# A change to a kernel

A Trainium2 kernel in raw Bass. Each change is traced through the code before it is run; then its result is given, and at the end why.

## The inputs

From the reference program:

~~~python
D_MODEL = 1024
BATCH = 1
SEQ = 256
DEPTH = 2
HEAD_DIM = 64
N_HEADS_A = D_MODEL // (2 * HEAD_DIM)
N_HEADS_B = D_MODEL // (2 * HEAD_DIM)
N_KV_B = N_HEADS_B // 4
N_HEADS_C = D_MODEL // HEAD_DIM
WINDOW_B = 128
DILATION_PAIRS = ((128, 1), (512, 4), (2048, 16))
BLOCK = 128
D_FF = 4 * D_MODEL
EPS = 1e-6
EVEN_IN_WIDTH = 3 * N_HEADS_A * HEAD_DIM + N_HEADS_B * HEAD_DIM + 2 * N_KV_B * HEAD_DIM
EVEN_MIX_WIDTH = (N_HEADS_A + N_HEADS_B) * HEAD_DIM
ODD_IN_WIDTH = 3 * N_HEADS_C * HEAD_DIM + N_HEADS_C
ODD_MIX_WIDTH = N_HEADS_C * HEAD_DIM
N_MIXERS = 2
N_ML_LAYERS = (DEPTH + 1) // 2
N_NSA_LAYERS = DEPTH // 2
RMS_EPS = 1e-6
LN_EPS = 1e-6
NEG_INF = -1e30
ML_INNER = 2 * D_MODEL
ML_HEADS = 4
ML_DH = ML_INNER // ML_HEADS
ML_CONV = 4
ML_QKV_BLK = 4
ML_NBLK = ML_INNER // ML_QKV_BLK
ML_CHUNK = 64
NSA_HEADS = 16
NSA_GROUPS = 4
NSA_HPG = NSA_HEADS // NSA_GROUPS
NSA_DK = 64
NSA_DV = 64
NSA_INNER = NSA_HEADS * NSA_DV
ROPE_DIM = NSA_DK // 4
CMP_BLOCK = 32
def setup_inputs(seed=0):
    out = dict(first_inputs(seed))
    for name, value in second_inputs(seed + 1).items():
        if name != "x":
            out[name + "_2"] = value
    return out
def setup_inputs(seed=0):
    import zlib
    import numpy as np
    out = dict(_drawn_inputs(seed))
    spreads = {}
    factors = {'g_mix': 3.781,
     'a_q_gain': 8.0,
     'a_k_gain': 8.0,
     'b_q_gain': 8.0,
     'b_k_gain': 8.0,
     'c_q_gain': 8.0,
     'c_k_gain': 8.0,
     'ml_norm_2': 3.593,
     'ml_conv_b_2': 3.734,
     'ml_ln_w_2': 8.0,
     'ml_skip_2': 8.0,
     'nsa_norm_2': 8.0,
     'nsa_b_gate_2': 29.739,
     'nsa_cmp_pe_2': 8.0,
     'final_norm_2': 25.84,
     'b_sinks': 38.913}
    for name, (base, spread) in spreads.items():
        noise = np.random.default_rng([zlib.crc32(name.encode()), seed]).standard_normal(out[name].shape)
        drawn = base * np.exp(spread * noise) if base else spread * noise
        out[name] = __import__('jax').numpy.asarray(drawn.astype(out[name].dtype))
    for name, factor in factors.items():
        out[name] = (out[name] * factor).astype(out[name].dtype)
    return out
~~~

## The kernel

This version passes the check below. Parts that the changes do not touch are left out, as marked.

~~~python
from contextlib import ExitStack, contextmanager
import numpy as np
import concourse.bass as bass
from concourse import mybir
F32 = mybir.dt.float32
F32R = mybir.dt.float32r
ALU = mybir.AluOpType
ACT = mybir.ActivationFunctionType
AX = mybir.AxisListType
P = 128
S = 256
TT = S // P
D = 1024
KT = D // P
DH = 64
# ... lines 16 to 18 left out
HEADS = 16
# ... lines 20 to 29 left out
WIDE = 2 * CW
WIDE_KT = KT // 2
# ... lines 32 to 36 left out
FIRST = {}
# ... lines 38 to 55 left out
    at, out = 0, {}
# ... lines 57 to 60 left out
def build(nc, x, chunks, small_in, const_in, even_in, nsa_in, fnorm_in, out):
    ctx = ExitStack()
    open_stages = []
    def sem(name):
        handle = nc.alloc_semaphore(name=name)
        if open_stages:
            open_stages[-1].append(handle)
        return handle
# ... lines 69 to 76 left out
    def sb(stack, name, shape, dt=F32):
        return stack.enter_context(nc.sbuf_tensor(name, shape, dt))
# ... lines 79 to 89 left out
    banks = ctx.enter_context(nc.psum_tensor("bank", [P, 8, 512], F32))
    bank = [banks[:, i, :] for i in range(8)]
# ... lines 92 to 95 left out
    ident, upper, ones = cn("ident"), cn("upper"), cn("ones")
# ... lines 97 to 107 left out
    def round_chunk(act, c, lap, slot, first_lap=False):
# ... lines 109 to 111 left out
        act.activation(w_hi[slot][:, :], raw[slot][:, :], ACT.Copy).then_inc(hi_ready, 1)
    def rest_chunk(dve, c, slot):
        dve.wait_ge(hi_ready, c + 1)
        dve.tensor_tensor(w_lo[slot][:, :], raw[slot][:, :], w_hi[slot][:, :].bitcast(F32),
                          ALU.subtract).then_inc(lo_ready, 1)
# ... lines 117 to 140 left out
    def token_tile(pe, slot, t, dst, y_hi, y_lo, k0=0, start=True, stop=True, ready=None):
        rows = slice(t * P, t * P + P)
# ... lines 143 to 157 left out
    class Norm:
# ... lines 159 to 165 left out
        def act(self, act):
# ... lines 167 to 169 left out
            for k in range(KT):
                if k % 2 == 0:
                    act.wait_ge(self.turned, k // 2 + 1)
                act.activation(self.h_hi[:, k, :], bank[4 + k // 2][:, (k % 2) * S:(k % 2) * S + S],
                               ACT.Copy, scale=self.gain[:, k:k + 1]).then_inc(self.hi_ready, 1)
        def dve(self, dve):
# ... lines 176 to 183 left out
            for k in range(KT):
                if k % 2 == 0:
                    dve.wait_ge(self.hi_ready, k + 2)
                dve.scalar_tensor_tensor(self.h_lo[:, k, :], bank[4 + k // 2][:, (k % 2) * S:(k % 2) * S + S],
                                         self.gain[:, k:k + 1], self.h_hi[:, k, :].bitcast(F32),
                                         ALU.mult, ALU.subtract).then_inc(self.h_lo_ready, 1)
        def pe(self, pe):
            pe.wait_ge(self.diag_ready, TT)
            for k in range(KT):
                for t in range(TT):
                    at = (k % 2) * S + t * P
                    last = pe.matmul(bank[4 + k // 2][:, at:at + P], xres[:, t, k * P:(k + 1) * P],
                                     self.diag[:, t, :], start=True, stop=True)
                if k % 2 == 1:
                    last.then_inc(self.turned, 1)
# ... lines 199 to 201 left out
    def out_stage(name, c0, y_hi, y_lo):
        n_chunks = D // CW
        with stage() as tmp:
            squares = sb(tmp, f"{name}_squares", [P, KT, CW])
            flag = sb(tmp, f"{name}_flag", [P, 1])
            added = sem(f"{name}_added")
# ... lines 208 to 212 left out
            def _(act):
                load_sqrt(act, flag)
                for n in range(n_chunks):
                    round_for(act, c0 + n)
                    act.wait_ge(added, n + 1)
# ... lines 218 to 227 left out
            def _(dve):
                for n in range(n_chunks):
# ... lines 230 to 233 left out
                    dve.tensor_tensor(res, bank[c % RING][:, :].rearrange("p (t n) -> p t n", t=TT), res,
                                      ALU.add).then_inc(added, 1)
# ... lines 236 to 398 left out
    def attention_stage(name, jobs, y_hi, y_lo, silu_z=None, scratch=None):
        n_jobs = len(jobs)
        KEYS = (P, S)
        SC = (0, P + 1)
        PS = (0, P)
        with stage() as tmp:
# ... lines 405 to 425 left out
            def _(pe):
                def score(i):
# ... lines 428 to 430 left out
                    for t in range(TT):
# ... lines 432 to 435 left out
                        for kt in range(t + 1 if more else 0):
                            last = pe.matmul(dst[:, kt * P:(kt + 1) * P], b["key_row"][kt].to_broadcast([P, P]),
                                             ident, start=False, stop=(kt == t))
# ... lines 439 to 447 left out
                def values(i):
# ... lines 449 to 453 left out
                    rows = slice(half * DH, (half + 1) * DH)
# ... lines 455 to 480 left out
            def _(act):
# ... lines 482 to 499 left out
                def close(i):
# ... lines 501 to 508 left out
                    act.activation(y_hi[:, pair, :], src, ACT.Copy).then_inc(y_hi_done, 1)
# ... lines 510 to 517 left out
            def _(dve):
# ... lines 519 to 551 left out
                def close(i):
# ... lines 553 to 555 left out
                    dve.tensor_tensor(y_lo[:, pair, :], src, y_hi[:, pair, :].bitcast(F32),
                                      ALU.subtract).then_inc(y_lo_done, 1)
# ... lines 558 to 570 left out
    ALL = slice(0, P)
    HALVES = (slice(0, DH), slice(DH, P))
    N_G = D // WIDE
    def wide_half(pe, c, t, dst, a_hi, a_lo, ks, start, stop):
        rows = slice(t * P, t * P + P)
        for n, k in enumerate(ks):
            w = slice(k % WIDE_KT * WIDE, (k % WIDE_KT + 1) * WIDE)
            last = product(pe, dst, a_hi[:, k, rows], a_lo[:, k, rows], w_hi[c % RING][:, w], w_lo[c % RING][:, w],
                           start and n == 0, stop and n == len(ks) - 1)
        return last
    class Turned:
# ... lines 582 to 586 left out
        def pe(self, pe, g, added=None):
            for t in range(TT):
                if added is not None:
                    pe.wait_ge(added, g * TT + t + 1)
                for k in range(g * WIDE_KT, (g + 1) * WIDE_KT):
                    last = pe.transpose(self.spot(k)[:, t * P:(t + 1) * P], xres[:, t, k * P:(k + 1) * P], ident)
                    if t == TT - 1 and k % 2 == 1:
                        last.then_inc(self.turned, 1)
        def act(self, act, g):
            for k in range(g * WIDE_KT, (g + 1) * WIDE_KT):
                if k % 2 == 0:
                    act.wait_ge(self.turned, k // 2 + 1)
                act.activation(h[:, k, 0, :], self.spot(k), ACT.Copy, scale=self.gain[:, k:k + 1])\
                   .then_inc(self.hi_done, 1)
        def dve(self, dve, g):
            for k in range(g * WIDE_KT, (g + 1) * WIDE_KT):
                if k % 2 == 0:
                    dve.wait_ge(self.hi_done, k + 2)
                dve.scalar_tensor_tensor(h[:, k, 1, :], self.spot(k), self.gain[:, k:k + 1],
                                         h[:, k, 0, :].bitcast(F32), ALU.mult, ALU.subtract).then_inc(self.lo_done, 1)
    class Stats:
# ... lines 608 to 611 left out
        def square(self, act, g, added=None):
            for t in range(TT):
                if added is not None:
                    act.wait_ge(added, g * TT + t + 1)
# ... lines 616 to 619 left out
        def mean(self, dve):
            at = self.at
            dve.wait_ge(self.squared, N_G * TT)
# ... lines 623 to 644 left out
    class HeadNorm:
        def __init__(self, stack, name, stats):
# ... lines 647 to 653 left out
            self.x_turned, self.kept = sem(f"{name}_xturned"), sem(f"{name}_kept")
# ... lines 655 to 679 left out
        def scale(self, dve, n, srcs):
            self.recip(dve, n, WIDE // DH)
            for t in range(TT):
                last = dve.tensor_tensor(self.xs[n % 2][:, t, :].rearrange("p (h d) -> p h d", d=DH),
                                         srcs[t].rearrange("p (h d) -> p h d", d=DH),
                                         self.ss[n % 2][:, 2, t, :].unsqueeze(2).to_broadcast([P, WIDE // DH, DH]), ALU.mult)
            last.then_inc(self.xs_ready, 1)
        def turn(self, pe, n, banks):
            pe.wait_ge(self.xs_ready, n + 1)
            for i in range(4):
                for t in range(TT):
                    last = pe.transpose(bank[banks[i // 2]][:, (i % 2) * S + t * P:(i % 2) * S + (t + 1) * P],
                                        self.xs[n % 2][:, t, i * P:(i + 1) * P], ident)
                if i % 2 == 1:
                    last.then_inc(self.x_turned, 1)
        def keep(self, act, n, banks, gain, dst):
            for i in range(2):
                act.wait_ge(self.x_turned, 2 * n + i + 1)
                last = act.activation(dst[:, 2 * i:2 * i + 2, :].rearrange("p a s -> p (a s)"), bank[banks[i]][:, :],
                                      ACT.Copy, scale=gain)
            last.then_inc(self.kept, 1)
    class Attention:
        KEYS = (P, S)
        SC = (0, P + 1)
        PS = (0, P)
# ... lines 705 to 716 left out
        def score(self, pe, i):
            b = self.pairs[i]
            at_bank = self.banks_of[i % 2]
            if i >= 2:
                pe.wait_ge(self.y_lo_done, i - 1)
            for t in range(TT):
                rows = b["key_rows"]
                for e in range(2):
                    half = HALVES[e]
                    last = pe.matmul(bank[at_bank[e]][:, self.PS[t]:self.PS[t] + self.KEYS[t]],
# ... lines 727 to 736 stand in the diff
            for e in range(2):
                for m in range(3):
                    at = (0, P + 1, 2 * P + 1)[m]
                    last = pe.transpose(bank[self.banks_of[i % 2][e]][:, m * P:(m + 1) * P],
                                        self.sc[i % 2][:, e, at:at + P], ident)
            last.then_inc(self.turned, 1)
        def values(self, pe, i):
            b = self.pairs[i]
# ... lines 745 to 747 left out
            for kt in range(TT):
                for e in range(2):
                    last = pe.matmul(dst[HALVES[e], kt * P:S], b["v"][e][kt],
                                     pt[:, e, kt * S:kt * S + S - kt * P], start=(kt == 0), stop=(kt == 1))
            last.then_inc(self.summed, 1)
        def sinks(self, pool, i):
            b = self.pairs[i]
            if b["sinks"] is not None:
                if i >= 2:
                    pool.wait_ge(self.exped, 4 * (i - 1))
                for e in range(2):
                    for t in range(TT):
                        at = self.SC[t] + self.KEYS[t]
                        last = pool.tensor_copy(self.sc[i % 2][:, e, at:at + 1], b["sinks"][e])
                last.then_inc(self.sink_set, 1)
        def exp(self, act, i):
# ... lines 764 to 767 left out
            for t in range(TT):
                n = self.KEYS[t] + (b["sinks"] is not None)
# ... lines 770 to 774 left out
        def keep(self, act, i):
# ... lines 776 to 779 left out
            act.activation(self.pt[i % 2][:, :, :], banks[:, b0:b0 + 2, 0:3 * P], ACT.Copy).then_inc(self.pt_ready, 1)
        def high(self, act, i):
            act.wait_ge(self.summed, i + 1)
            act.activation(self.y_hi[:, self.pairs[i]["tile"], :], bank[self.banks_of[i % 2][0]][:, 0:S],
                           ACT.Copy).then_inc(self.y_hi_done, 1)
        def mask(self, dve, i):
# ... lines 786 to 791 left out
            for t in range(TT):
                for e in range(2):
                    at = slice(self.PS[t], self.PS[t] + self.KEYS[t])
                    dve.tensor_tensor_reduce(self.sc[i % 2][:, e, self.SC[t]:self.SC[t] + self.KEYS[t]],
# ... lines 796 to 798 left out
        def scale(self, dve, i):
# ... lines 800 to 803 left out
            for t in range(TT):
                for e in range(2):
                    w = sc[:, e, self.SC[t]:self.SC[t] + self.KEYS[t]]
                    dve.tensor_scalar(w, w, st[:, 2, e, t:t + 1], None, ALU.mult).then_inc(self.scaled, 1)
        def low(self, dve, i):
            tile = self.pairs[i]["tile"]
            dve.wait_ge(self.y_hi_done, i + 1)
            dve.tensor_tensor(self.y_lo[:, tile, :], bank[self.banks_of[i % 2][0]][:, 0:S],
                              self.y_hi[:, tile, :].bitcast(F32), ALU.subtract).then_inc(self.y_lo_done, 1)
    def pair(**kw):
        base = dict(key_rows=None, sinks=None, biased=False)
        base.update(kw)
        return base
    class OutPhase:
        def __init__(self, name, c0, acc, order, att, turned, stats):
            self.c0, self.acc, self.order, self.att = c0, acc, order, att
            self.turned, self.stats = turned, stats
            self.added, self.t0_done = sem(f"{name}_added"), sem(f"{name}_t0")
# ... lines 822 to 829 left out
        def pe(self, pe, kept, first_kept):
            att, c0 = self.att, self.c0
            near, far = (0, 1), (2, 3)
            pe.wait_ge(lo_ready, c0 + 1)
            pe.wait_ge(kept, first_kept)
            self.half(pe, 0, 0, near, True, False)
            att.values(pe, 3)
            self.half(pe, 0, 0, far, False, False)
            att.turn(pe, 4)
            att.score(pe, 5)
            self.half(pe, 0, 1, near, True, False)
            att.values(pe, 4)
            self.half(pe, 0, 1, far, False, False).then_inc(chunk_used, 1)
            att.turn(pe, 5)
            att.score(pe, 6)
            pe.wait_ge(lo_ready, c0 + 2)
            pe.wait_ge(kept, first_kept + 1)
            self.half(pe, 1, 0, near, True, False)
            att.values(pe, 5)
            self.half(pe, 1, 0, far, False, False)
            att.turn(pe, 6)
            att.score(pe, 7)
            self.half(pe, 1, 1, near, True, False)
            att.values(pe, 6)
            self.half(pe, 1, 1, far, False, False).then_inc(chunk_used, 1)
            att.turn(pe, 7)
            pe.wait_ge(lo_ready, c0 + 3)
            self.half(pe, 2, 0, (4, 5), False, False)
            att.values(pe, 7)
            self.half(pe, 2, 1, (4, 5), False, False)
            self.half(pe, 2, 0, (6, 7), False, True).then_inc(self.t0_done, 1)
            self.half(pe, 2, 1, (6, 7), False, True).then_inc(chunk_used, 1)
            pe.wait_ge(lo_ready, c0 + 4)
            self.half(pe, 3, 0, range(4, 8), False, True).then_inc(self.t0_done, 1)
            self.turned.pe(pe, 0, self.added)
            self.half(pe, 3, 1, range(4, 8), False, True).then_inc(chunk_used, 1)
        def act(self, act):
# ... lines 867 to 886 left out
            self.stats.square(act, 0, self.added)
# ... lines 888 to 908 left out
        def add(self, dve, g):
            for t in range(TT):
# ... lines 911 to 915 left out
                dve.tensor_tensor(res, bank[self.acc[2 * g + t]][:, :], res, ALU.add).then_inc(self.added, 1)
    class Mlp:
        def __init__(self, stack, name, c0, inp, before, stats, up_banks, down_banks):
# ... lines 919 to 932 left out
            self.t0_done, self.added = sem(f"{name}_t0"), sem(f"{name}_added")
# ... lines 934 to 966 left out
        def keep_high(self, act, n):
            act.wait_ge(self.u_ready, n + 1)
            act.activation(self.hi_flat[:, n * 512:(n + 1) * 512], self.u[n % 2], ACT.Copy).then_inc(self.u_hi_ready, 1)
        def keep_low(self, dve, n):
            at = slice(n * 512, (n + 1) * 512)
            dve.wait_ge(self.u_hi_ready, n + 1)
            dve.tensor_tensor(self.lo_flat[:, at], self.u[n % 2], self.hi_flat[:, at].bitcast(F32), ALU.subtract)\
               .then_inc(self.u_lo_ready, 1)
        def act_up(self, act):
            c0 = self.c0
            self.inp.act(act, 1)
            self.before.stats.square(act, 1, self.before.added)
            for n in range(self.n_up):
# ... lines 980 to 983 left out
                for half in range(2):
                    act.activation(self.low[half], self.up_bank(n, half)[:, S:2 * S], ACT.Copy).then_inc(self.low_ready, 1)
# ... lines 986 to 1004 left out
        def pe_down(self, pe, nxt):
            d0 = self.c0 + self.n_up
            for n in range(N_G * self.n_deep):
# ... lines 1008 to 1017 left out
                if (g, kb) == (1, 1) and nxt is not None:
                    nxt.pe(pe, 0, self.added)
        def act_down(self, act, nxt):
            d0 = self.c0 + self.n_up
            for n in range(N_G * self.n_deep):
                round_for(act, d0 + n)
                g, kb = divmod(n, self.n_deep)
                if (g, kb) == (1, 1):
                    self.stats.square(act, 0, self.added)
                    if nxt is not None:
                        nxt.act(act, 0)
        def dve_down(self, dve, nxt):
            d0 = self.c0 + self.n_up
            for n in range(N_G * self.n_deep):
# ... lines 1032 to 1037 left out
        def add(self, dve, g):
            for t in range(TT):
# ... lines 1040 to 1044 left out
                dve.scalar_tensor_tensor(res, bank[self.down[2 * g + t]][:, :], self.before.stats.factor2(t), res,
                                         ALU.mult, ALU.add).then_inc(self.added, 1)
# ... lines 1047 to 1050 left out
    x_half = [sem(f"x_half{g}") for g in range(N_G)]
# ... lines 1052 to 1070 left out
    def ec(name):
        return econst[:, slice(*even_at[name])]
    slopes = [2.0 ** (-8.0 * (n + 1) / HEADS) for n in range(HEADS)]
# ... lines 1074 to 1077 left out
        both = dict(tile=tile, q=q_even[:, tile, :], mask=[bias[i % 2][:, e, :] for e in range(2)], biased=True)
# ... lines 1079 to 1096 left out
    mlp0 = Mlp(ms, "mlp0", FIRST["mlp0"], m0_turned, e_out, m0_stats, (0, 1, 2, 3), (4, 5, 6, 7))
    ms.close()
    class Forget:
        def __init__(self, stack, name, n, at=7):
# ... lines 1101 to 1103 left out
            self.nlog = sb(stack, f"{name}_nlog", [P, TT, n])
            self.c = sb(stack, f"{name}_c", [P, TT, n])
            self.key = sb(stack, f"{name}_key", [P, TT, n])
            self.ready = sem(f"{name}_fready")
            self.step = sem(f"{name}_fstep")
            self.nlog_ready = sem(f"{name}_nlog")
            self.sums = sem(f"{name}_fsums")
            self.kept = sem(f"{name}_fkept")
# ... lines 1112 to 1119 left out
        def nlog_dve(self, dve):
            dve.wait_ge(self.step, 3)
            dve.scalar_tensor_tensor(self.nlog[:, :, :], self.f[:, :, :], 0.0, self.e[:, :, :],
                                     ALU.min, ALU.subtract).then_inc(self.step, 1)
            dve.wait_ge(self.step, 4)
            dve.tensor_scalar(self.nlog[:, :, :], self.nlog[:, :, :], -1.0, None, ALU.mult)\
               .then_inc(self.nlog_ready, 1)
        def sums_dve(self, dve, more=None):
            dve.wait_ge(self.sums, 1)
            sums = self.bank[:, 0:TT * self.n].rearrange("p (t n) -> p t n", t=TT)
            dve.tensor_scalar(self.c[:, :, :], sums, -1.0, None, ALU.mult).then_inc(self.kept, 1)
            if more is None:
                dve.tensor_copy(self.key[:, :, :], sums).then_inc(self.kept, 1)
            else:
                dve.tensor_tensor(self.key[:, :, :], sums, more, ALU.add).then_inc(self.kept, 1)
        def pe(self, pe):
            n, a = self.n, self.nlog
            pe.wait_ge(self.nlog_ready, 1)
            pe.matmul(self.bank[:, 0:n], upper, a[:, 0, :], start=True, stop=True)
            pe.matmul(self.bank[:, n:2 * n], ones, a[:, 0, :], start=True, stop=False)
            pe.matmul(self.bank[:, n:2 * n], upper, a[:, 1, :], start=False, stop=True).then_inc(self.sums, 1)
    os_ = ExitStack()
    q_odd = sb(os_, "odd_q", [P, 8, S])
    k_odd = sb(os_, "odd_k", [P, 8, S])
    ov = sb(os_, "odd_v", [P, TT, D])
    oqg = sb(os_, "odd_qg", [P, 1])
    wf_hi = sb(os_, "wf_hi", [P, KT * HEADS], F32R)
    wf_lo = sb(os_, "wf_lo", [P, KT * HEADS], F32R)
    f_rows = sb(os_, "f_rows", [HEADS, S])
# ... lines 1149 to 1159 stand in the diff
    o_sq = sb(os_, "odd_x2", [P, TT, WIDE])
    oo_stats.scratch = [o_sq[:, t, :] for t in range(TT)]
    o_norm = HeadNorm(os_, "on", mlp0.stats)
    o_att = Attention(os_, "oat", pairs, oy_hi, oy_lo, (2, 3), (0, 1))
    o_out = OutPhase("oout", O_OUT, (4, 5, 6, 7), range(8), o_att, m1_turned, oo_stats)
    os_.close()
    ms = ExitStack()
    mlp1 = Mlp(ms, "mlp1", FIRST["mlp1"], m1_turned, o_out, m1_stats, (4, 5, 6, 7), (0, 1, 2, 3))
# ... lines 1168 to 1180 left out
    with nc.Block() as block:
        @block.sync
        def _(sp):
            xt = x[0].rearrange("(t p) d -> p t d", p=P)
            halves = [slice(0, CHUNK // 2), slice(CHUNK // 2, CHUNK)]
# ... lines 1186 to 1201 left out
        def _(pool):
            pool.wait_ge(qg_ready, 1)
            pool.wait_ge(econst_loaded, 16)
            for i, b in enumerate(e_att.pairs):
                e_att.sinks(pool, i)
                if i >= 2:
                    pool.wait_ge(e_att.maxed, 4 * (i - 1))
                for e in range(2):
                    n = 2 * b["tile"] + e
                    slope, table = (slopes[8 + n], "ln_count") if n < 8 else (slopes[n - 8], "window")
                    pool.tensor_scalar(bias[i % 2][:, e, :], ec("dist"), -float(np.float32(slope)), None,
                                       ALU.mult).then_inc(bias_scaled, 1)
# ... lines 1214 to 1219 stand in the diff
            pe.wait_ge(x_half[0], 16)
            e_turned.pe(pe, 0)
            pe.wait_ge(e_turned.lo_done, WIDE_KT)
            pe.wait_ge(first_lo, 1)
            wide_half(pe, 0, 0, bank[0][:, :], h_hi, h_lo, (0, 1), True, False)
            pe.wait_ge(lo_ready, 1)
            wide_half(pe, 0, 0, bank[0][:, :], h_hi, h_lo, (2, 3), False, False)
            pe.wait_ge(x_half[1], 16)
# ... lines 1228 to 1239 left out
            for g in range(2):
                for t in range(TT):
                    last = pe.transpose(bank[2][:, g * S + t * P:g * S + (t + 1) * P],
                                        xd[:, t, g, :, :].rearrange("p e d -> p (e d)"), ident)
            last.then_inc(e_norm.x_turned, 2)
            in_chunk(pe, 4, 1, (4, 5), e_norm)
            pe.wait_ge(e_norm.kept, 1)
            in_chunk(pe, 5, 0, (0, 1), e_norm)
            e_norm.turn(pe, 2, (4, 5))
            pe.wait_ge(e_norm.kept, 2)
# ... lines 1250 to 1252 left out
            pe.wait_ge(e_norm.kept, 3)
# ... lines 1254 to 1271 left out
            pe.wait_ge(e_norm.kept, 4)
            e_att.score(pe, 4)
            e_out.pe(pe, e_norm.kept, 4)
            mlp0.pe_up(pe)
            mlp0.pe_down(pe, o_turned)
# ... lines 1277 to 1279 left out
            o_turned.pe(pe, 1, mlp0.added)
# ... lines 1281 to 1284 left out
            for k in range(KT):
                w = slice(k * HEADS, (k + 1) * HEADS)
                last = product(pe, bank[0][0:HEADS, 0:S], wf_hi[:, w], wf_lo[:, w], h_hi[:, k, :], h_lo[:, k, :],
# ... lines 1288 to 1290 left out
            o_norm.turn(pe, 0, (4, 5))
            pe.wait_ge(f_kept, 1)
            for t in range(TT):
                last = pe.transpose(bank[1][:, P + t * HEADS:P + (t + 1) * HEADS], f_rows[:, t * P:(t + 1) * P],
                                    ident[0:HEADS, 0:HEADS])
            last.then_inc(f_turned, 1)
            in_chunk(pe, O_IN + 3, 1, (6, 7), o_norm)
            pe.wait_ge(o_norm.kept, 1)
# ... lines 1299 to 1307 stand in the diff
            o_att.score(pe, 1)
            pe.wait_ge(o_norm.kept, 3)
            pe.wait_ge(lo_ready, O_IN + 8)
            in_half(pe, O_IN + 7, 1, 0, 6).then_inc(o_norm.half_done, 1)
            o_att.values(pe, 0)
            in_half(pe, O_IN + 7, 1, 1, 7).then_inc(chunk_used, 1)
            o_att.turn(pe, 1)
            o_att.score(pe, 2)
# ... lines 1316 to 1324 left out
            pe.wait_ge(o_norm.kept, 4)
# ... lines 1326 to 1329 left out
            pe.wait_ge(o_norm.kept, 5)
            o_att.score(pe, 4)
            o_out.pe(pe, o_norm.kept, 5)
# ... lines 1333 to 1335 left out
        def _(act):
# ... lines 1337 to 1339 left out
            act.activation(w_hi[0][:, 0:CHUNK // 2], raw[0][:, 0:CHUNK // 2], ACT.Copy).then_inc(first_hi, 1)
            act.wait_ge(raw_loaded[0], 16)
            act.activation(w_hi[0][:, CHUNK // 2:], raw[0][:, CHUNK // 2:], ACT.Copy).then_inc(hi_ready, 1)
# ... lines 1343 to 1345 left out
            for g in range(N_G):
# ... lines 1347 to 1361 left out
            for t in range(TT):
                last = act.activation(vb[:, t, :], bank[2][:, t * CW + P:(t + 1) * CW], ACT.Copy, scale=e_stats.factor(t))
# ... lines 1364 to 1369 left out
            act.activation(kd[:, :, :].rearrange("p g s -> p (g s)"), bank[2][:, :], ACT.Copy, scale=sm("b_k_gain"))\
               .then_inc(e_norm.kept, 1)
# ... lines 1372 to 1398 left out
            act.activation(va[:, 0, :], bank[2][:, :], ACT.Copy, scale=e_stats.factor(0))
            e_att.high(act, 2)
            act.wait_ge(chunk_used, 9)
            act.activation(va[:, 1, :], bank[3][:, :], ACT.Copy, scale=e_stats.factor(1)).then_inc(e_norm.kept, 1)
            e_out.act(act)
            mlp0.act_up(act)
            mlp0.act_down(act, o_turned)
            o_turned.act(act, 1)
            mlp0.stats.square(act, 1, mlp0.added)
            mlp0.stats.factor_act(act)
# ... lines 1409 to 1417 left out
            o_norm.keep(act, 0, (4, 5), sm("c_k_gain"), k_odd[:, 0:4, :])
            round_for(act, O_IN + 3)
            act.wait_ge(o_norm.half_done, 2)
            o_norm.square(act, 1, 0, bank[6][:, :])
            act.wait_ge(chunk_used, O_IN + 4)
            o_norm.square(act, 1, 1, bank[7][:, :])
            o_norm.std(act, 1, 8)
            round_for(act, O_IN + 4)
# ... lines 1426 to 1431 stand in the diff
            act.wait_ge(chunk_used, O_IN + 6)
            act.activation(ov[:, 1, 0:WIDE], bank[5][:, :], ACT.Copy, scale=mlp0.stats.factor(1)).then_inc(o_norm.kept, 1)
            o_att.exp(act, 0)
            round_for(act, O_IN + 6)
            o_att.keep(act, 0)
            o_att.exp(act, 1)
            round_for(act, O_IN + 7)
            o_att.high(act, 0)
# ... lines 1440 to 1462 left out
            act.activation(ov[:, 0, WIDE:D], bank[6][:, :], ACT.Copy, scale=mlp0.stats.factor(0))
            act.wait_ge(chunk_used, O_IN + 12)
            act.activation(ov[:, 1, WIDE:D], bank[7][:, :], ACT.Copy, scale=mlp0.stats.factor(1)).then_inc(o_norm.kept, 1)
# ... lines 1466 to 1468 left out
            mlp1.stats.square(act, 1, mlp1.added)
        @block.vector
        def _(dve):
            dve.memset(ssq[:, :, N_G:], 0.0)
            e_turned.dve(dve, 0)
            dve.wait_ge(first_hi, 1)
            dve.tensor_tensor(w_lo[0][:, 0:CHUNK // 2], raw[0][:, 0:CHUNK // 2], w_hi[0][:, 0:CHUNK // 2].bitcast(F32),
                              ALU.subtract).then_inc(first_lo, 1)
            dve.wait_ge(hi_ready, 1)
            dve.tensor_tensor(w_lo[0][:, CHUNK // 2:], raw[0][:, CHUNK // 2:], w_hi[0][:, CHUNK // 2:].bitcast(F32),
                              ALU.subtract).then_inc(lo_ready, 1)
# ... lines 1480 to 1496 left out
            for t in range(TT):
                for twin in range(2):
                    last = dve.tensor_tensor(xd[:, t, :, twin, :],
                                             bank[2][:, t * CW:t * CW + P].rearrange("p (h d) -> p h d", d=DH),
                                             e_norm.ss[1][:, 2, t, 0:2].unsqueeze(2).to_broadcast([P, 2, DH]), ALU.mult)
# ... lines 1502 to 1524 left out
            mlp0.dve_up(dve)
            mlp0.dve_down(dve, o_turned)
            mlp0.add(dve, 1)
            o_turned.dve(dve, 1)
            mlp0.stats.head_eps(dve)
            mlp0.stats.factor_dve(dve)
# ... lines 1531 to 1533 left out
            dve.tensor_tensor(wf_lo[:, :], sm("w_forget"), wf_hi[:, :].bitcast(F32), ALU.subtract)\
# ... lines 1535 to 1540 left out
            dve.tensor_copy(f_rows[:, :], bank[0][0:HEADS, 0:S]).then_inc(f_kept, 1)
            rest_for(dve, O_IN + 2)
            dve.wait_ge(f_turned, 1)
            for t in range(TT):
                last = dve.scalar_tensor_tensor(forget.f[:, t, :], bank[1][:, P + t * HEADS:P + (t + 1) * HEADS],
                                                mlp0.stats.factor(t), sm("b_forget"), ALU.mult, ALU.add)
            last.then_inc(forget.ready, 1)
            rest_for(dve, O_IN + 3)
            o_norm.reduce(dve, 1, 8)
            o_norm.scale(dve, 1, [bank[6][:, :], bank[7][:, :]])
# ... lines 1551 to 1557 stand in the diff
            o_att.mask(dve, 1)
            o_att.scale(dve, 1)
            o_att.low(dve, 0)
            rest_for(dve, O_IN + 7)
            o_norm.reduce(dve, 2, 8)
            o_att.mask(dve, 2)
            o_norm.scale(dve, 2, [bank[6][:, :], bank[7][:, :]])
            o_att.scale(dve, 2)
# ... lines 1566 to 1589 left out
    def build_blocks(pool, j):
        for m, name in enumerate(("blk_q", "blk_k", "blk_v")):
            w4 = sm(name)[:, 4 * j:4 * j + 4]
            pool.tensor_tensor(bd[j % 2][m][:, :].rearrange("p (n i) -> p n i", i=4),
                               w4.unsqueeze(1).to_broadcast([P, 32, 4]),
                               cn("blk_mask").unsqueeze(2).to_broadcast([P, 32, 4]),
# ... lines 1596 to 1639 left out
    QUERY_KEYS, QUERY_AT = (P, S), (0, P)
    qk_stack = ExitStack()
    QK = sb(qk_stack, "ml_qk", [P, ML_TILES, 2, S])
    with stage() as tmp:
# ... lines 1644 to 1656 left out
        def _(pe):
# ... lines 1658 to 1664 left out
            for j in range(ML_TILES + 1):
# ... lines 1666 to 1676 left out
                if j >= 1:
                    a = j - 1
                    pe.wait_ge(vt_kept, a + 1)
                    for t in range(TT):
                        last = pe.transpose(bank[6 + a % 2][:, S + t * P:S + (t + 1) * P],
                                            vt[a % 2][:, t * P:(t + 1) * P], ident)
# ... lines 1683 to 1685 left out
            def scores(h):
                for t in range(TT):
                    at = slice(QUERY_AT[t], QUERY_AT[t] + QUERY_KEYS[t])
# ... lines 1689 to 1694 left out
            for t in range(TT):
                last = pe.transpose(bank[0][:, S + t * 8:S + t * 8 + 8], g8[:, t * P:(t + 1) * P], ident[0:8, 0:8])
# ... lines 1697 to 1702 left out
        def _(act):
            for j in range(ML_TILES):
                act.wait_ge(heads_done, j + 1)
                act.activation(QK[:, j, :, :].rearrange("p m s -> p (m s)"), bank[4 + j % 2][:, :], ACT.Copy)\
                   .then_inc(qk_kept, 1)
            act.wait_ge(gates_added, ML_TILES)
            act.activation(g8[:, :], bank[0][0:8, 0:S], ACT.Copy).then_inc(g8_kept, 1)
            ml_forget.act(act)
        @block.vector
        def _(dve):
# ... lines 1713 to 1724 left out
            dve.tensor_tensor(ig[:, :, :], src[:, :, 0:4], b[:, 0:4].unsqueeze(1).to_broadcast([P, TT, 4]),
                              ALU.add).then_inc(ig_kept, 1)
            dve.tensor_tensor(ml_forget.f[:, :, :], src[:, :, 4:8],
                              b[:, 4:8].unsqueeze(1).to_broadcast([P, TT, 4]), ALU.add).then_inc(ig_kept, 1)
# ... lines 1729 to 1731 left out
            ml_forget.sums_dve(dve, ig[:, :, :])
    with stage() as tmp:
# ... lines 1734 to 1739 left out
        decay_done, d_masked, d_max, m_ready = sem("ml_decay"), sem("ml_dmask"), sem("ml_dmax"), sem("ml_m")
# ... lines 1741 to 1744 left out
        KEYS, AT = QUERY_KEYS, QUERY_AT
# ... lines 1746 to 1756 left out
        def _(pe):
            for h in range(ML_HEADS):
                for t, kt in ((0, 0), (1, 0), (1, 1)):
                    at = AT[t] + kt * P
                    last = pe.matmul(bank[DECAY_BANK[h]][:, at:at + P],
                                     ml_forget.key[:, kt, h:h + 1].to_broadcast([P, P]),
                                     ident, start=True, stop=True)
                last.then_inc(decay_done, 1)
# ... lines 1765 to 1782 left out
        def _(dve):
            def decays(h):
                dve.wait_ge(decay_done, h + 1)
# ... lines 1786 to 1839 left out
        def _(act):
# ... lines 1841 to 1846 left out
            def keep(h):
                act.wait_ge(s_turned, h + 1)
                act.activation(pt[h], bank[DECAY_BANK[h]][:, 0:3 * P], ACT.Copy).then_inc(pt_kept, 1)
# ... lines 1850 to 1865 left out
    with stage() as tmp:
# ... lines 1867 to 1872 left out
        added = sem("ml_added")
# ... lines 1874 to 1881 left out
        def _(pe):
# ... lines 1883 to 1890 left out
            for g in range(n_groups):
                if g >= 2:
                    pe.wait_ge(added, 2 * (g - 1))
                for kb in range(depth):
                    c = c0 + g * depth + kb
                    pe.wait_ge(lo_ready, c + 1)
                    for t in range(TT):
                        for k in range(KT):
# ... lines 1899 to 1902 left out
                            rows = slice(t * P, (t + 1) * P)
# ... lines 1904 to 1915 left out
        def _(act):
            def high(j):
                act.wait_ge(o_ready, j + 1)
                act.activation(y_hi[:, j, :], Z[:, j, :], ACT.Copy).then_inc(o_hi, 1)
            load_sqrt(act, flag)
            for j in range(ML_TILES):
                act.activation(C[:, j, :], C[:, j, :], ACT.Copy, scale=skip[:, j:j + 1]).then_inc(sx_ready, 1)
# ... lines 1923 to 1928 left out
            for n in range(n_groups * depth):
# ... lines 1930 to 1932 left out
                if kb == depth - 1:
                    act.wait_ge(added, 2 * (g + 1))
                    square_sums(act, X[:, 0:KT, :], g)
        @block.vector
        def _(dve):
            for j in range(ML_TILES + 2):
# ... lines 1939 to 1943 left out
                if j >= 2:
                    a = j - 2
                    dve.wait_ge(o_hi, a + 1)
                    dve.tensor_tensor(y_lo[:, a, :], Z[:, a, :], y_hi[:, a, :].bitcast(F32),
                                      ALU.subtract).then_inc(y_lo_ready, 1)
            for n in range(n_groups * depth):
                g, kb = divmod(n, depth)
                rest_for(dve, c0 + n)
                if kb == depth - 1:
                    dve.wait_ge(chunk_used, c0 + n + 1)
                    for t in range(TT):
                        res = xres[:, t, g * CW:(g + 1) * CW]
                        dve.tensor_tensor(res, bank[4 + 2 * (g % 2) + t][:, 0:CW], res,
                                          ALU.add).then_inc(added, 1)
# ... lines 1958 to 1975 left out
    with ExitStack() as hs:
# ... lines 1977 to 2006 left out
        def g_dve(dve):
            dve.wait_ge(g_turned, 1)
            dve.tensor_tensor(gate[:, :, :], bank[6][:, 0:TT * GW].rearrange("p (t g) -> p t g", t=TT),
                              sm("b_gate").unsqueeze(1).to_broadcast([P, TT, GW]), ALU.add).then_inc(g_step, 1)
# ... lines 2011 to 2036 left out
        def keep_high(i):
            def work(act):
                act.wait_ge(k_dup, i + 1)
                for half in range(2):
# ... lines 2041 to 2043 left out
                    act.activation(kc[m][0][DH:P, g, 0:last_col], src[DH:P, 1:S], ACT.Copy).then_inc(k_hi_done, 1)
            return work
        def keep_low(i):
            def work(dve):
                dve.wait_ge(k_hi_done, 2 * (i + 1))
                for half in range(2):
# ... lines 2050 to 2053 left out
                    dve.tensor_tensor(kc[m][1][DH:P, g, 0:last_col], src[DH:P, 1:S],
                                      kc[m][0][DH:P, g, 0:last_col].bitcast(F32),
                                      ALU.subtract).then_inc(k_lo_done, 1)
# ... lines 2057 to 2073 left out
    with stage() as tmp:
# ... lines 2075 to 2104 left out
        def _(pe):
# ... lines 2106 to 2130 left out
            for m in range(2):
                pe.wait_ge(hid_ready, m + 1)
                pe.transpose(bank[m][:, P:P + N_WIN], hid[m][:, :], ident[0:N_WIN, 0:N_WIN]).then_inc(hid_turned, 1)
# ... lines 2134 to 2161 left out
        def _(act):
            for m in range(2):
                act.activation(pe_hl[m][0][:, :], sm("pe_v" if m else "pe_k"),
                               ACT.Copy).then_inc(pe_done, 1)
# ... lines 2166 to 2171 left out
            act.activation(hid_t[0][:, :], bank[0][:, P:P + N_WIN], ACT.Copy).then_inc(hid_t_ready, 1)
            act.wait_ge(hid_turned, 2)
            act.activation(hid_t[1][:, :], bank[1][:, P:P + N_WIN], ACT.Copy).then_inc(hid_t_ready, 1)
# ... lines 2175 to 2186 left out
            for n in range(8):
                act.wait_ge(c_turned, n + 1)
                act.activation(pc_t[0:N_CMP, 2 * n:2 * n + 2, :].rearrange("p h s -> p (h s)"),
                               bank[5 + n % 3][0:N_CMP, :], ACT.Copy).then_inc(c_kept, 1)
        @block.vector
        def _(dve):
# ... lines 2193 to 2206 left out
            for m in range(2):
                dve.wait_ge(pe_done, 2)
                dve.tensor_tensor(pe_hl[m][1][:, :], sm("pe_v" if m else "pe_k"),
                                  pe_hl[m][0][:, :].bitcast(F32),
                                  ALU.subtract).then_inc(pe_done, 1)
# ... lines 2212 to 2230 left out
            dve.tensor_tensor(by_row, by_row, cm[:, 0, :].unsqueeze(2).to_broadcast([P, n_rows, N_CMP]),
                              ALU.subtract).then_inc(cstep, 1)
# ... lines 2233 to 2295 left out
def shape_constants():
    r = np.arange(P)
    f = np.float32
    key = np.concatenate([np.arange(P), np.arange(S)])[None, :]
# ... lines 2300 to 2343 left out
def wide_chunks(w, places=None):
    k, n = w.shape
    rows = WIDE_KT * P
# ... lines 2347 to 2350 left out
def lay_out(a):
# ... lines 2352 to 2375 left out
    def rows(v):
# ... lines 2377 to 2418 left out
~~~

## The check

Each version is built for the chip and then run in the instruction-level simulator with its race detector on. The run must end, and the outputs must be finite and agree with the reference within bounds. A version can fail by a data race, a semaphore race, a deadlock, NaN or inf, wrong values, a read of memory that it has not written, or a refusal by the build. The simulator fills memory that was never written with NaN and refuses most reads of bytes that still belong to an earlier tile. The race detector takes semaphore waits and drains, with what follows from them, as order. Queue order serves between TensorE's matmuls and transposes, except in the row-tile case below; on another engine it does not order a compute instruction's write after an earlier compute instruction's read, whatever the distance. It also counts as data races, when nothing orders them, two engines on one PSUM bank and 32-partition quadrant, reads included; two matmuls from different row tiles of one tiling mode into one bank and quadrant; and two Pool instructions in which different Q7 cores both read or both write the same 16 partitions, the cores being counted from each operand's start partition. A wait on an engine's compute instruction covers its earlier compute instructions. Most reads of SBUF or PSUM bytes last written under another tensor's name are refused, padding included.

## Change 1, to the kernel above

~~~diff
--- before.py
+++ after.py
@@ -727,10 +727,8 @@
                                      b["q"][half, t * P:(t + 1) * P], b["k"][half, 0:self.KEYS[t]],
                                      start=True, stop=rows is None)
                 for e in range(2 if rows is not None else 0):
-                    for kt in range(t + 1):
-                        at = self.PS[t] + kt * P
-                        last = pe.matmul(bank[at_bank[e]][:, at:at + P], rows[e][kt].to_broadcast([P, P]),
-                                         ident, start=False, stop=(kt == t))
+                    last = pe.matmul(bank[at_bank[e]][:, self.PS[t]:self.PS[t] + self.KEYS[t]], rows[0][e],
+                                     rows[1][:, 0:self.KEYS[t]], start=False, stop=True)
             last.then_inc(self.scores, 1)
         def turn(self, pe, i):
             pe.wait_ge(self.scaled, 4 * (i + 1))
@@ -1149,11 +1147,17 @@
     oy_hi = sb(os_, "odd_y_hi", [P, KT, S], F32R)
     oy_lo = sb(os_, "odd_y_lo", [P, KT, S], F32R)
     forget = Forget(os_, "oddf", HEADS, 1)
+    ROWS = 32
+    nlog2 = sb(os_, "odd_nlog2", [P, TT, P // ROWS, ROWS])
+    decay = sb(os_, "odd_decay", [P, S], F32R)
+    pick = sb(os_, "odd_pick", [P, HEADS], F32R)
+    nlog2_cleared, nlog2_ready, decay_done, decay_kept, pick_ready = (
+        sem("nlog2_cleared"), sem("nlog2_ready"), sem("decay_done"), sem("decay_kept"), sem("pick_ready"))
     wf_split, oqg_ready = sem("wf_split"), sem("odd_qg_ready")
     f_done, f_kept, f_turned, f_scaled = sem("f_done"), sem("f_kept"), sem("f_turned"), sem("f_scaled")
     pairs = [pair(tile=i, q=q_odd[:, i, :], k=k_odd[:, i, :], mask=[causal, causal],
                   v=[[ov[:, t, n * DH:(n + 1) * DH] for t in range(TT)] for n in (2 * i, 2 * i + 1)],
-                  key_rows=[[forget.key[:, t, n:n + 1] for t in range(TT)] for n in (2 * i, 2 * i + 1)])
+                  key_rows=([pick[:, n:n + 1].to_broadcast([P, P]) for n in (2 * i, 2 * i + 1)], decay))
              for i in range(8)]
     O_IN, O_OUT = FIRST["odd_in"], FIRST["odd_out"]
     m1_turned = Turned("m1in", sm("g_mlp1"), (0, 1, 2, 3))
@@ -1214,6 +1218,8 @@
                     pool.wait_ge(bias_scaled, 2 * i + e + 1)
                     last = pool.tensor_tensor(bias[i % 2][:, e, :], bias[i % 2][:, e, :], ec(table), ALU.add)
                 last.then_inc(e_att.bias_ready, 1)
+            pool.wait_ge(mlp0.added, N_G * TT)
+            pool.memset(nlog2[:, :, :, :], 0.0).then_inc(nlog2_cleared, 1)
         @block.tensor
         def _(pe):
             pe.wait_ge(first_loaded, 32)
@@ -1299,9 +1305,14 @@
             in_chunk(pe, O_IN + 4, 0, (4, 5), o_norm)
             o_norm.turn(pe, 1, (6, 7))
             in_chunk(pe, O_IN + 5, 1, (4, 5), o_norm)
-            forget.pe(pe)
+            pe.wait_ge(nlog2_ready, 1)
+            rows_of = [nlog2[:, t, :, :].rearrange("p e r -> p (e r)") for t in range(TT)]
+            pe.matmul(bank[1][:, 0:P], rows_of[0], upper, start=True, stop=True)
+            pe.matmul(bank[1][:, P:S], rows_of[0], ones, start=True, stop=False)
+            pe.matmul(bank[1][:, P:S], rows_of[1], upper, start=False, stop=True).then_inc(decay_done, 1)
             pe.wait_ge(o_norm.kept, 2)
-            pe.wait_ge(forget.kept, 2)
+            pe.wait_ge(pick_ready, 1)
+            pe.wait_ge(decay_kept, 2)
             o_att.score(pe, 0)
             in_chunk(pe, O_IN + 6, 0, (6, 7), o_norm)
             o_att.turn(pe, 0)
@@ -1426,6 +1437,11 @@
             o_norm.keep(act, 1, (6, 7), oqg[:, 0:1], q_odd[:, 0:4, :])
             round_for(act, O_IN + 5)
             forget.act(act)
+            for rows, at in ((slice(0, ROWS), 0), (slice(ROWS, 2 * ROWS), ROWS), (slice(2 * ROWS, P), 0)):
+                last = act.activation(pick[rows, :], ident[rows, at:at + HEADS], ACT.Copy)
+            last.then_inc(pick_ready, 1)
+            act.wait_ge(decay_done, 1)
+            act.activation(decay[:, :], bank[1][:, 0:S], ACT.Copy).then_inc(decay_kept, 1)
             act.wait_ge(mlp0.stats.step, 4)
             act.wait_ge(o_norm.half_done, 3)
             act.activation(ov[:, 0, 0:WIDE], bank[4][:, :], ACT.Copy, scale=mlp0.stats.factor(0))
@@ -1551,7 +1567,14 @@
             rest_for(dve, O_IN + 4)
             rest_for(dve, O_IN + 5)
             forget.nlog_dve(dve)
-            forget.sums_dve(dve)
+            dve.wait_ge(forget.nlog_ready, 1)
+            dve.wait_ge(nlog2_cleared, 1)
+            for e in range(2):
+                last = dve.tensor_copy(nlog2[:, :, e, 0:HEADS], forget.nlog[:, :, :])
+            last.then_inc(nlog2_ready, 1)
+            dve.wait_ge(decay_kept, 1)
+            dve.tensor_tensor(decay[ROWS:2 * ROWS, :], bank[1][ROWS:2 * ROWS, 0:S],
+                              decay[ROWS:2 * ROWS, :].bitcast(F32), ALU.subtract).then_inc(decay_kept, 1)
             o_att.mask(dve, 0)
             o_att.scale(dve, 0)
             rest_for(dve, O_IN + 6)
~~~

### Trace

1. Inventory, in diff order.
- `Attention.score`: the per-`kt` key-row matmuls (`rows[e][kt]` broadcast against `ident`) become one per `e`: `rows[0][e]` against `rows[1][:, 0:KEYS[t]]`, into banks (2,3) or (0,1).
- Allocations: `nlog2` [128,2,4,32] F32 (1024 B), `decay` [128,256] F32R (1024 B), `pick` [128,16] F32R (64 B), five semaphores, `key_rows` as a tuple.
- Pool: wait `mlp0.added` >= 4, memset `nlog2`.
- PE: `forget.pe` replaced by three matmuls into bank 1, columns 0:256; waits on `pick_ready` 1 and `decay_kept` 2 replace `forget.kept` 2.
- ACT: three copies into `pick`, wait `decay_done`, copy bank 1 into `decay`.
- DVE: `sums_dve` replaced by two copies into `nlog2` and one subtract on partitions 32:64 of `decay`.

2. Is the sum still the same? Before, `pe.matmul(self.bank[:, 0:n], upper, a[:, 0, :])` gave, for key j and head n, the sum over tokens s of upper[s,j]·nlog[s,n]. Now `nlog2` is stationary and `upper` moving, giving row r, key j: sum of nlog2[s,r]·upper[s,j]. That is the transpose. For keys 128:256, `rows_of[0]` with `ones` and then `rows_of[1]` with `upper` match the old pair. The flattening `(e r)` puts head n in rows n and 32+n. The values agree; key column 200 holds all of tile 0 plus tokens up to 72 of tile 1.

3. Selection by `pick`. Rows 0:32 copy `ident[0:32, 0:16]`, so pick[p,n]=1 at p=n. Rows 32:64 copy `ident[32:64, 32:48]`, so 1 at p=32+n. Rows 64:128 copy `ident[64:128, 0:16]`, all zero. For n=0 rows 0 and 32 are taken; n=7, rows 7 and 39; n=15, rows 15 and 47. Each output row receives decay[n,j]+decay[32+n,j]. The old matmul placed key[j,n] in every output row, so the roles agree.

4. Precision. Does F32R lose the large cumulative sums? ACT rounds all of bank 1 into `decay`. DVE then writes exact minus rounded into rows 32:64: `bank[1][32:64] - decay[32:64]`. Rows 32+n and n held the same exact sums, because both `e` copies take `forget.nlog`. The high part stays in row n, the residual in row 32+n, and multiplying by 1.0 adds no further rounding. This is the split used for weights (`w_hi`, `w_lo`). The loss is only the rounding of the residual.

5. Could unused rows carry NaN into the contraction? `nlog2` columns 16:32 of each e, and e=2,3, come from `pool.memset(nlog2[:, :, :, :], 0.0)`, which covers everything. DVE waits `nlog2_cleared` 1 before its copies, PE waits `nlog2_ready` 1. All 128 rows of bank 1 become finite, ACT writes all 128x256 of `decay`, and the three ranges of `pick` cover 128x16. Each name is fully written before it is read.

6. Accumulation flags. For pair 0, t=0: the q·k matmuls start banks 2 and 3 at columns 0:128, then the pick matmuls run with `start=False`. For t=1, columns 128:384 are started, clearing the bits of the whole bank, but the t=0 group is already closed. The Trainium skill (PSUM) says such a clear touches bits, not data. Within t=1 the bits of 128:384 are set by q·k, so pick adds over all 256 columns. In bank 1 the start at 128:256 likewise follows the finished 0:128 group. For e=0 and e=1 the 64-row operands go to different banks. The new matmul spans all 128 rows, as the old `ident` one did, so no new pair of row tiles of one mode arises.

7. Bank 1 ordering. Its earlier contents are the f transposes at columns 128:160, read by DVE into `forget.f`. DVE's later `nlog2_ready` covers that read before PE writes. ACT reads after `decay_done` 1. DVE reads after `decay_kept` 1. PE's next writes there are in `score(pe, 1)`, behind `decay_kept` 2. ACT and DVE reads cannot overlap because DVE waits for ACT's increment. No bank conflict.

8. `decay_kept` as a semaphore: ACT adds 1, DVE waits 1 and adds the second, PE waits 2. DVE's own increment follows its wait, so only ACT can meet it. `nlog_ready` 1 closes DVE's own read after write on `forget.nlog`. `pick_ready` is on the last of three ACT copies and covers the earlier two.

9. Is there a cycle? ACT at `decay_done` has done round O_IN+5 and `forget.act`. PE needs `in_chunk(O_IN+5)`, whose low half DVE supplied by `rest_for(O_IN+2)` before `nlog_dve`, and then `nlog2_ready`. DVE needs step 3 from `forget.act` and Pool's memset. Pool needs `mlp0.added` 4: two `add` calls of two increments each, with `mlp0.add(dve, 1)` earlier on DVE. After `decay_done`, ACT feeds DVE, and DVE feeds PE. ACT's later wait, `half_done` 3, was due before the old `forget.pe` as well. No engine waits on something behind itself. Only PE's printed wait on `forget.kept` existed, and it went with its producer; `forget.sums` lost both its waiter and its increment.

10. Operand legality. Pool touches SBUF only. ACT ranges start at 0, 32 and 64. The DVE subtract has one PSUM and one SBUF input, all at partition 32. PE operands are F32 with F32 (`nlog2`, `upper`) or F32R with F32R (`pick`, `decay`). The zero-step stationary column existed before in F32; the Trainium skill does not say that F32R forbids it. `ident` reaches ACT ordered through PE transposes that used it and whose semaphores ACT waited on.

11. Memory reuse. `os_` follows `ms.close()`, so `nlog2` may lie over mlp0's bytes, and Pool is otherwise far ahead. `mlp0.added` 4 means the last down matmuls finished, and with them PE's reads of the hidden arrays. One activity remains after it: `mlp0.stats.square(act, 1, mlp0.added)`, whose scratch is in unprinted lines. Does it overlap? Sizes before `nlog2`: q, k, v 24576 B; wf pair 1024; f_rows 1024; oy pair 16384; then `oqg` and small `forget` tensors, near 43.7 KB into the stack. mlp0's two hidden arrays, 4096·256/128·4 = 32768 B each, plausibly cover that offset, but their order is left out. No overlap with the scratch can be shown.

12. Later reuse by mlp1: PE's last read of `pick` and `decay` is score 7, before `pe_up` on the same queue, and mlp1's hidden writes need PE results. Even pairs have `key_rows=None`, so the new branch is skipped. The later `decay_done = sem("ml_decay")` is a separate semaphore bound after this block. The five semaphores' total cannot be formed from the print.

13. Weighing. The arithmetic, clearing, bank ordering and waits all close. The riskiest new access is Pool's memset of `nlog2` over retired mlp0 bytes, closed against the PE reads by `pool.wait_ge(mlp0.added, N_G * TT)`; the remaining doubt is the unseen statistics scratch, which would be a race. The forecast is a pass.

Verdict before the run: it passes the check (chance of passing: 79 in 100).

### Result

The version passed the check. It also gave the right result on a Trainium2 chip.

## Why change 1 passed

A near version failed with a data race:

~~~text
PsumBankConflict: PSUM bank conflict (core 0): PE WRITE(bank) and the earlier PE WRITE(bank) both use PSUM bank 3, partitions 0-31, and nothing orders them: the earlier instruction is PE instruction #1611 and engine PE is only synchronized with PE instructions through #1609. PSUM collision: two Tensor Engine matmuls from different row tiles (stationary operands at SBUF partitions 64 and 0, tiling mode 64x128) write the same PSUM bank quadrant (partitions 0-127 and 0-127) without ordering. The PE array runs different row tiles of one tiling mode concurrently; on trn2 this is NRT error 1004 (PSUM_COLLISION) at 4 or more fp32 columns per matmul and silently wrong sums at 1-2 columns.
[cut]
~~~

From that version to this one:

~~~diff
--- before.py
+++ after.py
@@ -1149,7 +1149,7 @@
     forget = Forget(os_, "oddf", HEADS, 1)
     ROWS = 32
-    nlog2 = sb(os_, "odd_nlog2", [P, TT, 2, ROWS])
-    decay = sb(os_, "odd_decay", [2 * ROWS, S], F32R)
-    pick = sb(os_, "odd_pick", [2 * ROWS, HEADS], F32R)
+    nlog2 = sb(os_, "odd_nlog2", [P, TT, P // ROWS, ROWS])
+    decay = sb(os_, "odd_decay", [P, S], F32R)
+    pick = sb(os_, "odd_pick", [P, HEADS], F32R)
     nlog2_cleared, nlog2_ready, decay_done, decay_kept, pick_ready = (
         sem("nlog2_cleared"), sem("nlog2_ready"), sem("decay_done"), sem("decay_kept"), sem("pick_ready"))
@@ -1158,5 +1158,5 @@
     pairs = [pair(tile=i, q=q_odd[:, i, :], k=k_odd[:, i, :], mask=[causal, causal],
                   v=[[ov[:, t, n * DH:(n + 1) * DH] for t in range(TT)] for n in (2 * i, 2 * i + 1)],
-                  key_rows=([pick[:, n:n + 1].to_broadcast([2 * ROWS, P]) for n in (2 * i, 2 * i + 1)], decay))
+                  key_rows=([pick[:, n:n + 1].to_broadcast([P, P]) for n in (2 * i, 2 * i + 1)], decay))
              for i in range(8)]
     O_IN, O_OUT = FIRST["odd_in"], FIRST["odd_out"]
@@ -1308,7 +1308,7 @@
             pe.wait_ge(nlog2_ready, 1)
             rows_of = [nlog2[:, t, :, :].rearrange("p e r -> p (e r)") for t in range(TT)]
-            pe.matmul(bank[1][0:2 * ROWS, 0:P], rows_of[0], upper, start=True, stop=True)
-            pe.matmul(bank[1][0:2 * ROWS, P:S], rows_of[0], ones, start=True, stop=False)
-            pe.matmul(bank[1][0:2 * ROWS, P:S], rows_of[1], upper, start=False, stop=True).then_inc(decay_done, 1)
+            pe.matmul(bank[1][:, 0:P], rows_of[0], upper, start=True, stop=True)
+            pe.matmul(bank[1][:, P:S], rows_of[0], ones, start=True, stop=False)
+            pe.matmul(bank[1][:, P:S], rows_of[1], upper, start=False, stop=True).then_inc(decay_done, 1)
             pe.wait_ge(o_norm.kept, 2)
             pe.wait_ge(pick_ready, 1)
@@ -1438,10 +1438,9 @@
             round_for(act, O_IN + 5)
             forget.act(act)
-            for e in range(2):
-                at = slice(e * ROWS, (e + 1) * ROWS)
-                last = act.activation(pick[at, :], ident[at, e * ROWS:e * ROWS + HEADS], ACT.Copy)
+            for rows, at in ((slice(0, ROWS), 0), (slice(ROWS, 2 * ROWS), ROWS), (slice(2 * ROWS, P), 0)):
+                last = act.activation(pick[rows, :], ident[rows, at:at + HEADS], ACT.Copy)
             last.then_inc(pick_ready, 1)
             act.wait_ge(decay_done, 1)
-            act.activation(decay[:, :], bank[1][0:2 * ROWS, 0:S], ACT.Copy).then_inc(decay_kept, 1)
+            act.activation(decay[:, :], bank[1][:, 0:S], ACT.Copy).then_inc(decay_kept, 1)
             act.wait_ge(mlp0.stats.step, 4)
             act.wait_ge(o_norm.half_done, 3)
~~~

The easiest place to break is bank 3 in `o_att.score` for pair 0. For `e = 1` the q·k matmul takes its stationary operand from `HALVES[1]`, partitions 64 to 127, and the new `pick`/`decay` matmul then adds into the same columns.

In the near version `pick` and `decay` had `2 * ROWS` = 64 partitions from 0. Both matmuls then ran in mode 64x128 from row tiles 64 and 0 into bank 3. That is the pair type the message names; its being q·k followed by `pick` for `e = 1` is likely, since no code line is named.

Here `decay` is `[P, S]`, `pick` is `[P, HEADS]`, and the stationary operand is `to_broadcast([P, P])`. The added matmul uses all 128 rows, so it is not another row tile of the 64-row mode. Before the change, the `[P, P]` key row against `ident` gave the same protection.

The deciding rule is in the message and in the Trainium skill (PSUM): different row tiles of one tiling mode may not write one bank and quadrant unordered. TensorE queue order does not cover that case.

The widening needs clean extra rows. The whole-tile memset of `nlog2`, the matmuls into `bank[1][:, ...]`, the full copy into `decay` and the zero block of `ident` copied into `pick` rows 64 to 127 make them contribute zero.

The trace in hindsight. The forecast was right. Step 6 decided it: the new matmul spans 128 rows, so no new pair of row tiles of one mode arises. Step 5 supports it, with every padding row written and finite. Step 11 rested on left-out lines, the order of mlp0's allocations and the scratch of its statistics. The pass leaves no race there in the simulator. Step 10's doubt about a zero-step F32R stationary operand is settled: it was built and ran, on the chip as well. Step 13 ranks the memset as the riskiest access, while the near run shows that the row count of `pick` and `decay` was the closer danger.

To carry over. When a matmul is added to an accumulation whose other matmuls contract over 64 rows at partition 64, compare row tile and tiling mode for each pair writing that bank and quadrant. If the contraction is widened to 128 rows to avoid a clash, check that every added row is written and contributes zero.
